# A change to a kernel

A Trainium2 kernel in Tile. Each change is traced through the code before it is run; then its result is given, and at the end why.

## The inputs

From the reference program:

~~~python
D_MODEL = 1024
BATCH = 1
SEQ = 1024
DEPTH = 1
CHUNK = 64
QBLK = 128
N_MIXERS = 4
N_MEM = 256
ATT_HEADS = 16
ATT_HD = D_MODEL // ATT_HEADS
ML_HEADS = 4
ML_DK = D_MODEL // 2 // ML_HEADS
ML_DV = D_MODEL // ML_HEADS
GLA_HEADS = 4
GLA_DK = D_MODEL // 2 // GLA_HEADS
GLA_DV = D_MODEL // GLA_HEADS
GLA_RANK = 16
GLA_TAU = 16.0
XA_HEADS = 4
XA_HD = D_MODEL // XA_HEADS
D_FF = 2816
CONV_W = 3
DN_ALPHA = (2.0 * DEPTH) ** 0.25
DN_BETA = (8.0 * DEPTH) ** -0.25
LN_EPS = 1e-5
RMS_EPS = 1e-6
FOX_F_BIAS = 2.0
ML_F_BIAS = 3.0
SB_IN = 3 * D_MODEL
FOX_IN = 3 * D_MODEL + ATT_HEADS
ML_WIDTHS = [ML_HEADS * ML_DK, ML_HEADS * ML_DK, ML_HEADS * ML_DV, ML_HEADS * ML_DV, ML_HEADS, ML_HEADS]
GLA_WIDTHS = [GLA_HEADS * GLA_DK, GLA_HEADS * GLA_DK, GLA_HEADS * GLA_DV, GLA_HEADS * GLA_DV, GLA_RANK]
kernel_name = 'hybrid_sb_fox_mlstm_gla_trunk'
F32 = jnp.float32
_drawn_inputs = setup_inputs
def setup_inputs(seed: int = 0) -> dict:
    key = jax.random.key(seed)
    ks = iter(jax.random.split(key, 32))
    D = D_MODEL
    n_occ = [len(range(m, DEPTH, N_MIXERS)) for m in range(N_MIXERS)]
    nrm = lambda shape, s: jax.random.normal(next(ks), shape, F32) * s
    return {
        'x': jax.random.normal(next(ks), (BATCH, SEQ, D), F32),
        'mem': jax.random.normal(next(ks), (BATCH, N_MEM, D), F32),
        'ln_g': 1.0 + nrm((DEPTH, 3, D), 0.02),
        'ln_b': nrm((DEPTH, 3, D), 0.02),
        'mix_wo': _dense(next(ks), (DEPTH, D, D), D, DN_BETA),
        'sb_win': _dense(next(ks), (n_occ[0], D, SB_IN), D),
        'fox_win': _dense(next(ks), (n_occ[1], D, FOX_IN), D),
        'fox_bf': FOX_F_BIAS + nrm((n_occ[1], ATT_HEADS), 0.1),
        'ml_win': _dense(next(ks), (n_occ[2], D, sum(ML_WIDTHS)), D),
        'ml_bi': nrm((n_occ[2], ML_HEADS), 0.1),
        'ml_bf': ML_F_BIAS + nrm((n_occ[2], ML_HEADS), 0.1),
        'gla_win': _dense(next(ks), (n_occ[3], D, sum(GLA_WIDTHS)), D),
        'gla_wa2': _dense(next(ks), (n_occ[3], GLA_RANK, GLA_HEADS * GLA_DK), GLA_RANK),
        'gla_ba': nrm((n_occ[3], GLA_HEADS * GLA_DK), 0.1),
        'gla_norm_g': 1.0 + nrm((n_occ[3], GLA_DV), 0.02),
        'xa_wq': _dense(next(ks), (DEPTH, D, D), D),
        'xa_wkv': _dense(next(ks), (DEPTH, D, 2 * D), D),
        'xa_wo': _dense(next(ks), (DEPTH, D, D), D, DN_BETA),
        'ffn_up': _dense(next(ks), (DEPTH, D, 2 * D_FF), D),
        'ffn_conv': _dense(next(ks), (DEPTH, CONV_W, 1, 2 * D_FF), CONV_W),
        'ffn_conv_b': nrm((DEPTH, 2 * D_FF), 0.02),
        'ffn_down': _dense(next(ks), (DEPTH, D_FF, D), D_FF, DN_BETA),
    }
def setup_inputs(seed=0):
    import zlib
    import numpy as np
    out = dict(_drawn_inputs(seed))
    spreads = {}
    factors = {'ffn_conv_b': 6.444}
    for name, (base, spread) in spreads.items():
        noise = np.random.default_rng([zlib.crc32(name.encode()), seed]).standard_normal(out[name].shape)
        drawn = base * np.exp(spread * noise) if base else spread * noise
        out[name] = __import__('jax').numpy.asarray(drawn.astype(out[name].dtype))
    for name, factor in factors.items():
        out[name] = (out[name] * factor).astype(out[name].dtype)
    return out
~~~

## The kernel

This version passes the check below. Parts that the changes do not touch are left out, as marked.

~~~python
from contextlib import ExitStack
import numpy as np
import concourse.bass as bass
import concourse.tile as tile
import concourse.bacc as bacc
from concourse import mybir
from concourse.bass_utils import run_bass_kernel_spmd
from concourse.masks import make_identity
F32 = mybir.dt.float32
R = mybir.dt.float32r
AF = mybir.ActivationFunctionType
ALU = mybir.AluOpType
AX = mybir.AxisListType
PSUM = bass.MemoryType.PSUM
DRAM = bass.MemoryType.DRAM
P = 128
D = 1024
T = 1024
KT = D // P
NTB = T // P
H = 16
M = 256
XH = 4
NFF = 22
ALPHA = 2.0 ** 0.25
EPS = 1e-5
def trunk(ctx, tc, out, xT, xn, memT, wqk, wv, wo, xq, xk, xv, xo, up, cw, dn, lng, lnb):
    nc = tc.nc
    pool = tc.tile_pool
    const = ctx.enter_context(pool(name="const", bufs=1))
    wrawp = ctx.enter_context(pool(name="wraw", bufs=2))
    whlp = ctx.enter_context(pool(name="whl", bufs=2))
    smallp = ctx.enter_context(pool(name="small", bufs=4))
    ps = ctx.enter_context(pool(name="ps", bufs=1, space=PSUM))
    dram = ctx.enter_context(pool(name="dram", bufs=1, space=DRAM))
    ident = const.tile([P, P], F32, name="ident")
    make_identity(nc, ident)
    mhalf = const.tile([P, 1], F32, name="mhalf")
    nc.vector.memset(mhalf, -0.5)
    o_d = [dram.tile([P, KT, P], F32, name=f"o_d{i}") for i in range(NTB)]
    o2_d = [[dram.tile([P, n, P], F32, name=f"o2_d{i}_{n}") for n in (6, 2)] for i in range(NTB)]
    km_d = [dram.tile([P, M], F32, name=f"km_d{i}") for i in range(KT)]
    vm_d = dram.tile([P, 2, D], F32, name="vm_d")
    h1_d = [dram.tile([P, D], F32, name=f"h1_d{i}") for i in range(NTB)]
    h2_d = [dram.tile([P, D], F32, name=f"h2_d{i}") for i in range(NTB)]
    def acc_tile(shape=(P, 512), name="acc"):
        return ps.tile(list(shape), F32, name=name, tag="acc", bufs=2)
    def pv_tile(shape=(P, 512), name="pv"):
        return ps.tile(list(shape), F32, name=name, tag="pv", bufs=2)
    def z_tile(shape=(P, 512), name="z"):
        return ps.tile(list(shape), F32, name=name, tag="z", bufs=2)
    def tp_tile(shape=(P, 512), name="tp"):
        return ps.tile(list(shape), F32, name=name, tag="tp", bufs=2)
    def split(src, hi, lo, eng_hi="act", eng_lo="dve"):
        if eng_hi == "act":
            nc.scalar.copy(out=hi, in_=src)
        elif eng_hi == "dve":
            nc.vector.tensor_copy(out=hi, in_=src)
        else:
            nc.gpsimd.tensor_scalar(out=hi, in0=src, scalar1=1.0, scalar2=0.0, op0=ALU.mult, op1=ALU.add)
        if eng_lo == "dve":
            nc.vector.tensor_tensor(out=lo, in0=src, in1=hi.bitcast(F32), op=ALU.subtract)
        else:
            nc.gpsimd.tensor_tensor(out=lo, in0=src, in1=hi.bitcast(F32), op=ALU.subtract)
    def load_w(src, eng_hi="pool", eng_lo="pool", dst=None, raw=None):
        if raw is None:
            raw = wrawp.tile([P, 1024], F32, name="wraw")
        nc.sync.dma_start(out=raw, in_=src)
        if dst is None:
            hl = whlp.tile([P, 2, 1024], R, name="whl")
        else:
            hl = dst
        split(raw, hl[:, 0], hl[:, 1], eng_hi, eng_lo)
        return hl
    def mm3(o, lh, ll, rh, rl, first, last):
        nc.tensor.matmul(o, lhsT=lh, rhs=rh, start=first, stop=False)
        nc.tensor.matmul(o, lhsT=lh, rhs=rl, start=False, stop=False)
        nc.tensor.matmul(o, lhsT=ll, rhs=rh, start=False, stop=last)
    xTc = ExitStack()
    xTp = xTc.enter_context(pool(name="xTp", bufs=1, side="right"))
    att_c = ExitStack()
    att = att_c.enter_context(pool(name="att", bufs=1))
    att2 = att_c.enter_context(pool(name="att2", bufs=1))
    att3_c = ExitStack()
    att3 = att3_c.enter_context(pool(name="att3", bufs=1))
    xh = xTp.tile([P, KT, T], R, name="xh")
    xl = xTp.tile([P, KT, T], R, name="xl")
    def halves():
        return ((n, slice(512 * n, 512 * n + 512)) for n in range(2))
    def qk_tiles(h):
        return [(att2 if h % 2 else att3).tile([P, T], R, name=f"{n}{h % 2}") for n in ("q1", "q2", "k1")]
    def evacuate(acc, n=512):
        pj = att.tile([P, 512], F32, name="pj", bufs=3)
        nc.scalar.copy(out=pj[:, :n], in_=acc)
        return pj[:, :n]
    def qk_out(qk, acc, ns):
        q1, q2, k1 = qk
        pj = evacuate(acc)
        for dst, r in ((q1, slice(0, 64)), (k1, slice(64, 128))):
            nc.scalar.copy(out=dst[r, ns], in_=pj[r])
        nc.gpsimd.tensor_tensor(out=q1[64:128, ns], in0=pj[0:64], in1=q1[0:64, ns].bitcast(F32), op=ALU.subtract)
        nc.gpsimd.tensor_tensor(out=k1[0:64, ns], in0=pj[64:128], in1=k1[64:128, ns].bitcast(F32), op=ALU.subtract)
        nc.sync.dma_start(out=q2[0:64, ns].bitcast(F32), in_=q1[64:128, ns].bitcast(F32))
        nc.sync.dma_start(out=q2[64:128, ns].bitcast(F32), in_=q1[0:64, ns].bitcast(F32))
    def v_out(pair, acc, n):
        vst, vend = pair
        vT = att.tile([P, 514], F32, name="vT", bufs=2)
# ... lines 108 to 111 left out
        nc.scalar.copy(out=vT[:, 2:514], in_=acc)
        nc.scalar.copy(out=vend[:, 4 * n:4 * n + 4], in_=vT[:, 129:514:P])
        dv = att.tile([P, 512], F32, name="pj", bufs=3)
# ... lines 115 to 120 left out
    CHUNK = 512
    def proj_part(w, acc, kt, ns):
        mm3(acc, w[:, 0, kt], w[:, 1, kt], xh[:, kt, ns], xl[:, kt, ns], kt == 0, kt == KT - 1)
    def weights(src):
        raw = wrawp.tile([P, 1024], F32, name="wraw")
        nc.sync.dma_start(out=raw, in_=src)
        hl = whlp.tile([P, 2, 1024], R, name="whl")
        for c in range(0, 1024, CHUNK):
            split(raw[:, c:c + CHUNK], hl[:, 0, c:c + CHUNK], hl[:, 1, c:c + CHUNK], "pool", "pool")
        return hl.rearrange("p a (k m) -> p a k m", k=KT)
    def vst_tile(pr):
        p = att2 if pr % 2 else att3
        return p.tile([P, KT, 2, 128], R, name=f"vst{pr % 2}"), p.tile([P, NTB], F32, name=f"vend{pr % 2}")
    heads = {}
    pairs = {}
# ... lines 136 to 159 left out
    def z_piece(h, i, sig):
        q1, q2, k1 = heads[h]
        tb = slice(P * i, P * i + P)
        S = P * (i + 1)
# ... lines 164 to 173 left out
    def t_piece(sigs, d, b0):
        last = b0 == 2 * d
        slots = [(b0, 0), (b0, 1)] + ([(b0 + 1, 1)] if last else [(b0 + 1, 0), (b0 + 1, 1)])
        wT = att.tile([P, 2, 4, P], R, name="wT", bufs=4)
        tp = tp_tile((P, 4, P))
        for k, (j, u) in enumerate(slots):
            nc.tensor.transpose(out=tp[:, k], in_=sigs[2 * d + u][:, P * j:P * j + P], identity=ident)
        k = len(slots)
        split(tp[:, :k], wT[:, 0, :k], wT[:, 1, :k])
        return wT
    def pv_piece(h, d, b0, wT, pv):
        vst, hh = pairs[h // 2][0], h % 2
        for j in (b0, b0 + 1):
            last = j == 2 * d + 1
            sl = slice(2, 3) if last else slice(2 * (j - b0), 2 * (j - b0) + 2)
            o = pv[:, int(last):]
            if last:
                nc.tensor.matmul(o[0:64], lhsT=vst[:, j, hh, 0:64], rhs=wT[:, 1, sl], start=False, stop=False)
            nc.tensor.matmul(o, lhsT=vst[:, j, hh], rhs=wT[:, 0, sl], start=j == 0, stop=last)
            if not last:
                nc.tensor.matmul(o[0:64], lhsT=vst[:, j, hh, 0:64], rhs=wT[:, 1, sl], start=False, stop=False)
    def o_piece(h, d, pv):
        r = slice(64 * (h % 2), 64 * (h % 2) + 64)
        if h % 2 == 0 and d == 3:
            state["oT"] = att.tile([P, NTB, P], F32, name="oT", bufs=2)
        vend = pairs[h // 2][1]
        t1 = att.tile([P, 2, P], F32, name="pv1", bufs=2)
# ... lines 201 to 207 left out
    ATT_PE = 0.109 * 36 * 2 + 0.218 * 20
    LEAD = -5
    LAG = 3
    def attention(others):
        seq = [(h, q) for h in range(H) for q in (((3, 0), (2, 1)) if h < H - 1 else ((2, 1), (0, 3)))]
        clock = {"t": 0.0, "n": 0}
        pend = []
        def spend(dt):
            clock["t"] += dt
            if clock["t"] > (H - 1) * ATT_PE:
                return
            while clock["n"] < LEAD + 24 * clock["t"] / ATT_PE:
                clock["n"] += 1
                next(others, None)
        def z_steps(h, quad, sigs):
            while h not in ready:
                next(others)
                clock["n"] += 1
            sig = att.tile([P, 18 * P], F32, name="sig", bufs=2)
            c = 0
            for d in quad:
                for i in (2 * d, 2 * d + 1):
                    sigs[i] = sig[:, c:c + P * (i + 1)]
                    c += P * (i + 1)
                    z_piece(h, i, sigs[i])
                    yield 0.109 * (i + 1)
        def flush():
            h, d, b0, wT, pv = pend.pop(0)
            pv_piece(h, d, b0, wT, pv)
            if b0 == 2 * d:
                o_piece(h, d, pv)
            return 0.436
        def t_steps(h, quad, sigs):
            for d in quad:
                pv = None
                for b0 in range(0, 2 * d + 2, 2):
                    wT = t_piece(sigs, d, b0)
                    yield 0.109 * (4 if b0 < 2 * d else 3)
                    if pv is None:
                        pv = pv_tile((P, 2, P), name="pv")
                    pend.append((h, d, b0, wT, pv))
                    if len(pend) > LAG:
                        yield flush()
# ... lines 251 to 275 left out
    wts = []
    def mem_steps():
        mp = mem_c.enter_context(pool(name="memp", bufs=1, side="right", reuse_waits="tile"))
        wop = mem_c.enter_context(pool(name="wop", bufs=1, side="right", reuse_waits="tile"))
        state["rp"] = mem_c.enter_context(pool(name="rp", bufs=2, side="right", reuse_waits="tile"))
        mh = mp.tile([P, KT, M], R, name="mh")
        ml = mp.tile([P, KT, M], R, name="ml")
        for k4 in range(2):
            mraw = wrawp.tile([P, 4, M], F32, name="wraw")
# ... lines 285 to 287 left out
        for n, ns in halves():
            accs = [acc_tile(name="vacc") for m in range(2)]
            for k2 in range(KT // 2):
                w = load_w(xv[n, k2], "act", "pool", raw=mp.tile([P, 1024], F32, name="xraw", bufs=2)).rearrange("p a (k m) -> p a k m", k=2)
# ... lines 292 to 299 left out
        for dq in range(KT):
            w = load_w(xk[dq], "pool", "pool", raw=mp.tile([P, 1024], F32, name="xraw", bufs=2)).rearrange("p a (k m) -> p a k m", k=KT)
            wts.append(load_w(wo[dq], "act", "dve", wop.tile([P, 2, D], R, name=f"wo{dq}")))
# ... lines 303 to 308 left out
    def other_steps():
        yield from proj_steps()
        xTc.close()
        while not state["att3 done"]:
            yield
        att3_c.close()
        yield from mem_steps()
    heads[0], heads[1], pairs[0], pairs[1] = qk_tiles(0), qk_tiles(1), vst_tile(0), vst_tile(1)
    w0, wv0 = [], []
    for k2 in range(KT // 2):
        for src, lst in ((wqk[0], w0), (wv[0], wv0)):
            cs = slice(2 * P * k2, 2 * P * k2 + 2 * P)
            if k2 == 0:
                lst += [wrawp.tile([P, 1024], F32, name="wraw"), whlp.tile([P, 2, 1024], R, name="whl")]
            nc.sync.dma_start(out=lst[0][:, cs], in_=src[:, cs])
            split(lst[0][:, cs], lst[1][:, 0, cs], lst[1][:, 1, cs], "pool", "pool")
        for kt in (2 * k2, 2 * k2 + 1):
            xr = att.tile([P, 18 * P], F32, name="sig", bufs=2)
# ... lines 327 to 336 left out
    for n, ns in halves():
        qk_out(heads[0], accs[n], ns)
    for n, ns in halves():
# ... lines 340 to 343 left out
    for _ in others:
        pass
    def load_ln(p, n):
        g = p.tile([P, D], F32, name="lng", bufs=1)
        b = p.tile([P, D], F32, name="lnb", bufs=1)
        nc.sync.dma_start(out=g, in_=lng[n:n + 1].broadcast_to([P, D]))
        nc.sync.dma_start(out=b, in_=lnb[n:n + 1].broadcast_to([P, D]))
        return g, b
    def layer_norm(r, g, b, spread=False):
        st = smallp.tile([P, 2, 6], F32, name="st")
        for c in range(2):
            nc.vector.bn_stats(out=st[:, c], in_=r[c])
        mv = smallp.tile([P, 2], F32, name="mv")
        nc.vector.bn_aggr(out=mv, in_=st)
        rs = smallp.tile([P, 1], F32, name="rs")
        nc.vector.tensor_scalar(out=rs, in0=mv[:, 1:2], scalar1=EPS, scalar2=None, op0=ALU.add)
        nc.gpsimd.tensor_tensor(out=rs, in0=rs, in1=mhalf, op=ALU.pow)
        if spread:
            nm = smallp.tile([P, 1], F32, name="nm")
            nc.vector.scalar_tensor_tensor(out=nm, in0=mv[:, 0:1], scalar=-1.0, in1=rs, op0=ALU.mult, op1=ALU.mult)
            for c in range(2):
                cs = slice(512 * c, 512 * c + 512)
                nc.scalar.activation(out=r[c], in_=r[c], func=AF.Identity, scale=rs, bias=nm)
                nc.gpsimd.tensor_tensor(out=r[c], in0=r[c], in1=g[:, cs], op=ALU.mult)
                nc.vector.tensor_tensor(out=r[c], in0=r[c], in1=b[:, cs], op=ALU.add)
            return
        for c in range(2):
            cs = slice(512 * c, 512 * c + 512)
            nc.vector.scalar_tensor_tensor(out=r[c], in0=r[c], scalar=mv[:, 0:1], in1=g[:, cs],
                                           op0=ALU.subtract, op1=ALU.mult)
            nc.vector.scalar_tensor_tensor(out=r[c], in0=r[c], scalar=rs, in1=b[:, cs],
                                           op0=ALU.mult, op1=ALU.add)
    def out_ln(k, i, src, wts, res, rp, gb, dst_d, evac):
        ob = wrawp.tile([P, KT, P], F32, name="wraw")
        obhl = whlp.tile([P, 2, KT, P], R, name="whl")
        k0 = 0
        for part in src[i] if isinstance(src[i], list) else [src[i]]:
            ks = slice(k0, k0 + part.shape[1])
            k0 = ks.stop
            (nc.sync if src is o2_d and ks.start else nc.scalar).dma_start(out=ob[:, ks], in_=part)
            split(ob[:, ks], obhl[:, 0, ks], obhl[:, 1, ks])
        r = [rp.tile([P, 512], F32, name=f"r{n}") for n in range(2)]
        for n in range(2):
            nc.scalar.dma_start(out=r[n], in_=res[i][:, 512 * n:512 * n + 512])
        accs = [(pv_tile if k % 2 else acc_tile)(name="yacc") for n in range(2)]
        for kt in range(KT):
            for n in range(2):
                ns = slice(512 * n, 512 * n + 512)
                mm3(accs[n], obhl[:, 0, kt], obhl[:, 1, kt], wts[kt][:, 0, ns], wts[kt][:, 1, ns],
                    kt == 0, kt == KT - 1)
        for n in range(2):
            nc.vector.scalar_tensor_tensor(out=r[n], in0=r[n], scalar=ALPHA, in1=accs[n],
                                           op0=ALU.mult, op1=ALU.add)
        layer_norm(r, *gb)
        for c in range(2):
            nc.sync.dma_start(out=dst_d[i][:, 512 * c:512 * c + 512], in_=r[c])
            tp = tp_tile((P, 4, P))
            for b in range(4):
                nc.tensor.transpose(out=tp[:, b], in_=r[c][:, P * b:P * b + P], identity=ident)
            evac(i, c, tp)
    att_c.close()
    h1c = ExitStack()
    h1p = h1c.enter_context(pool(name="h1p", bufs=1, reuse_waits="tile"))
    h1h = h1p.tile([P, KT, T], R, name="h1h")
    h1l = h1p.tile([P, KT, T], R, name="h1l")
    def h1_evac(i, c, tp):
        split(tp, h1h[:, 4 * c:4 * c + 4, P * i:P * i + P], h1l[:, 4 * c:4 * c + 4, P * i:P * i + P])
    with ExitStack() as c1:
        lnp = c1.enter_context(pool(name="ln1", bufs=1, side="right", reuse_waits="tile"))
        gb = load_ln(lnp, 0)
        for k, i in enumerate((4, 5, 2, 3, 0, 1, 6, 7)):
            out_ln(k, i, o_d, wts, xn, state["rp"], gb, h1_d, h1_evac)
    mem_c.close()
    wo2c = ExitStack()
    wo2p = wo2c.enter_context(pool(name="wo2p", bufs=1, side="right", reuse_waits="tile"))
    wts2 = [wo2p.tile([P, 2, D], R, name=f"wo2{kt}") for kt in range(KT)]
    with ExitStack() as c2:
        xp = c2.enter_context(pool(name="xp", bufs=2, side="right", reuse_waits="tile"))
        for hd in range(XH):
            kraw = xp.tile([P, 2, M], F32, name="kraw", bufs=1)
            for d in range(2):
                nc.sync.dma_start(out=kraw[:, d], in_=km_d[2 * hd + d])
            vraw = xp.tile([P, 2, M], F32, name="vraw", bufs=1)
            nc.sync.dma_start(out=vraw, in_=vm_d[:, :, M * hd:M * hd + M])
            kh = xp.tile([P, 2, 2, M], R, name="kh", bufs=1)
            vh = xp.tile([P, 2, 2, M], R, name="vh", bufs=1)
# ... lines 430 to 435 left out
            for th in range(2):
                ts = slice(512 * th, 512 * th + 512)
                q2 = xp.tile([P, 2, 2, 512], R, name="q2T")
# ... lines 439 to 444 left out
                pT = xp.tile([P, 2, 2, 512], R, name="pT")
                for b in range(4):
# ... lines 447 to 450 left out
                    nm = smallp.tile([P, 1], F32, name="nm")
                    nc.vector.reduce_max(out=nm, in_=s, axis=AX.X)
                    nc.vector.tensor_scalar(out=nm, in0=nm, scalar1=-1.0 / 16.0, scalar2=None, op0=ALU.mult)
                    p = xp.tile([P, M], F32, name="p", bufs=4)
                    sm = smallp.tile([P, 1], F32, name="sm")
                    nc.scalar.activation(out=p, in_=s, func=AF.Exp, bias=nm, scale=1.0 / 16.0, accum_out=sm)
                    nc.vector.reciprocal(out=sm, in_=sm)
                    nc.vector.tensor_scalar(out=p, in0=p, scalar1=sm, scalar2=None, op0=ALU.mult)
                    tp = tp_tile((P, 2, P), name="tpp")
                    for m in range(2):
                        nc.tensor.transpose(out=tp[:, m], in_=p[:, P * m:P * m + P], identity=ident)
                    split(tp, pT[:, 0, :, bs], pT[:, 1, :, bs])
                for d in range(2):
                    acc = pv_tile(name="o2acc")
                    for m in range(2):
                        vs = slice(P * d, P * d + P)
                        mm3(acc, vh[:, 0, m, vs], vh[:, 1, m, vs], pT[:, 0, m], pT[:, 1, m], m == 0, m == 1)
                    o2 = xp.tile([P, 4, P], F32, name="o2")
                    nc.scalar.copy(out=o2, in_=acc.rearrange("p (a b) -> p a b", a=4))
                    for b in range(4):
                        dst = o2_d[4 * th + b][hd == XH - 1]
                        nc.sync.dma_start(out=dst[:, (2 * hd + d) % 6], in_=o2[:, b])
    h1c.close()
    b4c = ExitStack()
    b4p = b4c.enter_context(pool(name="b4p", bufs=1, reuse_waits="tile"))
    bs = {n: b4p.tile([P, 2, 4, 512], R, name=f"b_{n}") for n in ("11", "21-11", "22", "12-22")}
    h2c = ExitStack()
    h2p = h2c.enter_context(pool(name="h2p", bufs=1, reuse_waits="tile"))
    h2f = h2p.tile([P, KT, T], F32, name="h2f")
    def h2_evac(i, c, tp):
        th, cs = i // 4, slice(P * (i % 4), P * (i % 4) + P)
        ts = slice(P * i, P * i + P)
        nc.scalar.copy(out=h2f[:, 4 * c:4 * c + 4, ts], in_=tp)
        if c == th:
            d = bs[("11", "22")[th]]
            split(h2f[:, 4 * c:4 * c + 4, ts], d[:, 0, :, cs], d[:, 1, :, cs])
        if c == 1:
            d = bs[("21-11", "12-22")[th]]
            t = lnp.tile([P, 4, P], F32, name="bt", bufs=2)
            x, y = h2f[:, 0:4, ts], h2f[:, 4:8, ts]
            x, y = (x, y) if th else (y, x)
            (nc.vector if i >= NTB - 2 else nc.gpsimd).tensor_tensor(out=t, in0=x, in1=y, op=ALU.subtract)
            split(t, d[:, 0, :, cs], d[:, 1, :, cs])
    def up_raw(c, raws=None):
        if raws is None:
            raw = wrawp.tile([P, 1024], F32, name="wraw")
            nc.sync.dma_start(out=raw, in_=up[c])
            return raw[:, 0:512], raw[:, 512:1024]
        for n in range(2):
            nc.sync.dma_start(out=raws[n], in_=up[c][:, 512 * n:512 * n + 512])
        return raws
    def first_operands(a21, a22, t):
        first = whlp.tile([P, 2, 2, 512], R, name="whl")
        split(a22, first[:, 0, 0], first[:, 0, 1], "act", "pool")
        nc.vector.tensor_tensor(out=t, in0=a21, in1=a22, op=ALU.add)
        split(t, first[:, 1, 0], first[:, 1, 1], "act", "pool")
        return first
    with ExitStack() as c3:
        lnp = c3.enter_context(pool(name="ln2", bufs=1, side="right", reuse_waits="tile"))
        rp = c3.enter_context(pool(name="rp2", bufs=2, side="right", reuse_waits="tile"))
        gb = load_ln(lnp, 1)
        early = []
        for i in range(NTB):
            out_ln(i, i, o2_d, wts2, h1_d, rp, gb, h2_d, h2_evac)
        for ch in (0, NFF):
            raws = [rp.tile([P, 512], F32, name=f"r{n}") for n in range(2)] if early else None
            t = lnp.tile([P, 512], F32, name="wt0", bufs=1)
            early.append(first_operands(*up_raw(ch + 1, raws), t))
    wo2c.close()
    e1c = ExitStack()
    b3p = e1c.enter_context(pool(name="b3p", bufs=1, side="right", reuse_waits="tile"))
    bs.update({n: b3p.tile([P, 2, 4, 512], R, name=f"b_{n}") for n in ("11+22", "11+12", "21+22")})
    e1a = e1c.enter_context(pool(name="e1a", bufs=1, side="right", reuse_waits="tile"))
    def operands(ch):
        a21, a22 = up_raw(ch + 1)
        first = early.pop(0) if early else first_operands(a21, a22, e1a.tile([P, 512], F32, name="wt", bufs=3))
        a11, a12 = up_raw(ch)
        ops = {"22": first[:, 0], "21+22": first[:, 1]}
        for n, x, y, op in (("11", a11, None, None), ("11+12", a11, a12, ALU.add), ("11+22", a11, a22, ALU.add),
                            ("21-11", a21, a11, ALU.subtract), ("12-22", a12, a22, ALU.subtract)):
            d = ops[n] = e1a.tile([P, 2, 512], R, name="ws", bufs=5)
            if y is not None:
                t = e1a.tile([P, 512], F32, name="wt", bufs=3)
                nc.vector.tensor_tensor(out=t, in0=x, in1=y, op=op)
                x = t
            split(x, d[:, 0], d[:, 1], "act", "pool")
        return {n: d.rearrange("p a (k m) -> p a k m", k=4) for n, d in ops.items()}
    def product(o, a, b, first, last):
        for k in range(4):
            mm3(o, a[:, 0, k], a[:, 1, k], b[:, 0, k], b[:, 1, k], first and k == 0, last and k == 3)
    first_ops = operands(0)
    for n, (x, y) in {"11+22": ((0, 0), (1, 1)), "11+12": ((0, 0), (0, 1)), "21+22": ((1, 0), (1, 1))}.items():
        for k in range(4):
            t = e1a.tile([P, 512], F32, name="wt", bufs=3)
            x_, y_ = (h2f[:, 4 * c + k, 512 * th:512 * th + 512] for c, th in (x, y))
            (nc.vector if k < 2 else nc.gpsimd).tensor_tensor(out=t, in0=x_, in1=y_, op=ALU.add)
            split(t, bs[n][:, 0, k], bs[n][:, 1, k])
    h2c.close()
    e1b = e1c.enter_context(pool(name="e1b", bufs=1, side="right", reuse_waits="tile"))
    cws = e1b.tile([P, 2 * NFF, 4], F32, name="cws")
    nc.sync.dma_start(out=cws, in_=cw)
    us = [e1b.tile([P, T + 2], F32, name=f"u{i}") for i in range(4)]
    for u in us:
        nc.vector.memset(u[:, 0:2], 0.0)
    def up_pair(ch, ops, ua, ub):
        h0, h1 = slice(2, 514), slice(514, 1026)
        def saved(o):
            t = e1a.tile([P, 512], F32, name="ms", bufs=4)
            nc.scalar.copy(out=t, in_=o)
            return t
        def combine(out, x, y, op=ALU.add):
            nc.vector.tensor_tensor(out=out, in0=x, in1=y, op=op)
        p = z_tile(name="m4")
        product(p, ops["22"], bs["21-11"], True, True)
        s4 = saved(p)
        q = z_tile(name="m2")
        product(q, ops["21+22"], bs["11"], True, True)
        combine(ub[:, h0], q, s4)
        r = acc_tile(name="m3")
        product(r, ops["11"], bs["12-22"], True, True)
        s3 = saved(r)
        s = pv_tile(name="m5")
        product(s, ops["11+12"], bs["22"], True, True)
        combine(ua[:, h1], s, s3)
        t = tp_tile(name="m1")
        product(t, ops["11+22"], bs["11+22"], True, True)
        combine(s3, t, s3)
        combine(s4, t, s4)
        combine(s3, s3, q, ALU.subtract)
        combine(s4, s4, s, ALU.subtract)
        q = acc_tile(name="m6")
        product(q, ops["21-11"], bs["11+12"], True, True)
        combine(ub[:, h1], q, s3)
        s = pv_tile(name="m7")
        product(s, ops["12-22"], bs["21+22"], True, True)
        combine(ua[:, h0], s, s4)
    def conv(u, ch, cv):
        for th in range(2):
            ts = slice(512 * th, 512 * th + 512)
            nc.scalar.activation(out=cv[:, ts], in_=u[:, 2 + 512 * th:514 + 512 * th], func=AF.Identity,
                                 scale=cws[:, ch, 2:3], bias=cws[:, ch, 3:4])
            for tap in range(2):
                nc.vector.scalar_tensor_tensor(out=cv[:, ts], in0=u[:, tap + 512 * th:tap + 512 * th + 512],
                                               scalar=cws[:, ch, tap:tap + 1], in1=cv[:, ts],
                                               op0=ALU.mult, op1=ALU.add)
    g_d = [dram.tile([P, T], F32, name=f"g_d{j}") for j in range(NFF)]
    for j in range(0, NFF, 2):
        gate = []
        for half in range(2):
            ch = j + NFF * half
            up_pair(ch, operands(ch) if ch else first_ops, *us[2 * half:2 * half + 2])
            for c in range(2):
                cv = e1b.tile([P, T], F32, name=f"cv{2 * half + c}")
                conv(us[2 * half + c], ch + c, cv)
                if half == 0:
                    nc.scalar.activation(out=cv, in_=cv, func=AF.Gelu_apprx_tanh)
                    gate.append(cv)
                else:
                    nc.vector.tensor_tensor(out=cv, in0=gate[c], in1=cv, op=ALU.mult)
                    nc.sync.dma_start(out=g_d[j + c], in_=cv)
    e1c.close()
    b4c.close()
    NH = NFF // 2
    plans = {1: (("11", "22", ALU.add), ("11", "22", ALU.add)),
             2: (("21", "22", ALU.add), ("11",)),
             3: (("11",), ("12", "22", ALU.subtract)),
             4: (("22",), ("21", "11", ALU.subtract)),
             5: (("11", "12", ALU.add), ("22",)),
             6: (("21", "11", ALU.subtract), ("11", "12", ALU.add)),
             7: (("12", "22", ALU.subtract), ("21", "22", ALU.add))}
    with ExitStack() as c4:
        ea = c4.enter_context(pool(name="ea", bufs=1, reuse_waits="tile"))
        ep = c4.enter_context(pool(name="ep", bufs=1, reuse_waits="tile"))
        g_raw = {}
        def g_block(n, kt):
            th, kh = int(n[0]) - 1, int(n[1]) - 1
            if (n, kt) not in g_raw:
                if n == "21":
                    t = ea.tile([P, 512], F32, name="g21", bufs=NH + 2)
                elif n == "11":
                    if kt % 2 == 0:
                        g_raw["pair"] = ep.tile([P, 2, 512], F32, name="g11", bufs=6)
                    t = g_raw["pair"][:, kt % 2]
                else:
                    t = (ea if n == "22" and kt < 4 else ep).tile([P, 512], F32, name=f"g{n}_{kt}")
# ... lines 636 to 639 left out
        def w_blocks(ns, kt):
            ts = {}
            for n in ns:
                if n == "22":
# ... lines 644 to 646 left out
                    t = w_kept[kt] = ea.tile([P, 512], F32, name="g21", bufs=NH + 2)
                else:
                    if not w_free:
                        pair = wrawp.tile([P, 2, 512], F32, name="wraw")
# ... lines 651 to 656 left out
        def operand(plan, blocks, d, lo):
            x = blocks[plan[0]]
            if len(plan) > 1:
                t = ea.tile([P, 512], F32, name="sum", bufs=4)
                nc.vector.tensor_tensor(out=t, in0=x, in1=blocks[plan[1]], op=plan[2])
                x = t
            split(x, d[:, 0], d[:, 1], "act", lo)
        def operands2(ms, kt, a, w):
            need = [sorted({n for m in ms for n in plans[m][s] if isinstance(n, str)}) for s in range(2)]
            gs, ws = {n: g_block(n, kt) for n in need[0]}, w_blocks(need[1], kt)
            for k, m in enumerate(ms):
                operand(plans[m][0], gs, a[k], "dve")
                operand(plans[m][1], ws, w[k], "pool")
        def rows(n):
            th, nh = int(n[0]) - 1, int(n[1]) - 1
            return [(4 * th + b, slice(512 * nh, 512 * nh + 512)) for b in range(4)]
        rs = [ep.tile([P, D], F32, name=f"y{i}") for i in range(NTB)]
        quarters = {n: [rs[i][:, ns] for i, ns in rows(n)] for n in ("11", "12", "21", "22")}
        def residual(n, b):
            i, ns = rows(n)[b]
            t = ea.tile([P, 512], F32, name="sum", bufs=4)
            nc.sync.dma_start(out=t, in_=h2_d[i][:, ns])
            return t
        def plus(n, b, x, y, op=ALU.add, scale=None, eng=None):
            if scale is None:
                (eng or nc.vector).tensor_tensor(out=quarters[n][b], in0=x, in1=y, op=op)
            else:
                nc.vector.scalar_tensor_tensor(out=quarters[n][b], in0=x, scalar=scale, in1=y, op0=ALU.mult, op1=op)
        def finish(i):
            layer_norm((rs[i][:, 0:512], rs[i][:, 512:1024]), *gb, spread=i in (0, 1, 4, 6))
            for n in range(2):
                ns = slice(512 * n, 512 * n + 512)
                (nc.scalar if n else nc.sync).dma_start(out=out[i, :, ns], in_=rs[i][:, ns])
        def down(y, b, a, w, kt):
            bb = slice(P * b, P * b + P)
            mm3(y[b], a[:, 0, bb], a[:, 1, bb], w[:, 0], w[:, 1], kt == 0, kt == NH - 1)
        def operand_tiles():
            a = ea.tile([P, 2, 2, 512], R, name="aop", bufs=3)
            w = whlp.tile([P, 2, 2, 512], R, name="whl")
            return (a[:, 0], a[:, 1]), (w[:, 0], w[:, 1])
        c11, c12, c21, c22 = (quarters[n] for n in ("11", "12", "21", "22"))
        banks = [acc_tile, acc_tile, pv_tile, pv_tile, z_tile, z_tile, tp_tile, tp_tile]
        for ms in ((2, 4), (6, 1)):
# ... lines 700 to 714 left out
            for b in range(4):
# ... lines 716 to 718 left out
                else:
                    t = ep.tile([P, 512], F32, name="h2r", bufs=4)
# ... lines 721 to 724 left out
        gb = load_ln(ep, 2)
        LATE = 4
        LN_AT = [(5, 2), (5, 6), (5, 10), (7, 3)]
        for n, m in enumerate((3, 5, 7)):
            y = [f(name="y") for f in banks[4 * (n % 2):4 * (n % 2) + 4]]
            late = []
            for kt in range(NH):
# ... lines 732 to 735 left out
                else:
                    if kt == NH - 2:
                        a = ea.tile([P, 2, 2, 512], R, name="aop", bufs=3)
                    at = a[:, kt - NH + 2] if kt >= NH - 2 else ep.tile([P, 2, 512], R, name="g11", bufs=6)
                    wt = ep.tile([P, 2, 512], R, name="g11", bufs=6)
# ... lines 741 to 753 left out
            for b in range(4):
# ... lines 755 to 759 left out
                elif m == 5:
                    t = ep.tile([P, 512], F32, name="h2r", bufs=4)
# ... lines 762 to 767 left out
def kernel(**inputs):
# ... lines 769 to 772 left out
    def cols(w, m):
        n = w.shape[1] // m
        return w.reshape(KT, P, n, m).transpose(2, 1, 0, 3)
# ... lines 776 to 795 left out
    aps = {k: nc.dram_tensor(f"in_{k}", v.shape, F32, kind="ExternalInput").ap() for k, v in arrays.items()}
    out = nc.dram_tensor("out_0_dram", (NTB, P, D), F32, kind="ExternalOutput").ap()
# ... lines 798 to 802 left out
~~~

## The check

Each version is built for the chip and then run in the instruction-level simulator with its race detector on. The run must end, and the outputs must be finite and agree with the reference within bounds. A version can fail by a data race, a semaphore race, a deadlock, NaN or inf, wrong values, a read of memory that it has not written, or a refusal by the build. The simulator fills memory that was never written with NaN and refuses most reads of bytes that still belong to an earlier tile. Tile gives a tile its slot at its first write; tiles of one tag take their slots in the order in which the code first writes them, while other ready work may be reordered; a deadlock over slots is found when the kernel is built.

## Change 1, to the kernel above

~~~diff
--- before.py
+++ after.py
@@ -72,10 +72,10 @@
             hl = dst
         split(raw, hl[:, 0], hl[:, 1], eng_hi, eng_lo)
         return hl
-    def mm3(o, lh, ll, rh, rl, first, last):
-        nc.tensor.matmul(o, lhsT=lh, rhs=rh, start=first, stop=False)
-        nc.tensor.matmul(o, lhsT=lh, rhs=rl, start=False, stop=False)
-        nc.tensor.matmul(o, lhsT=ll, rhs=rh, start=False, stop=last)
+    def mm3(o, lh, ll, rh, rl, first, last, more=False):
+        nc.tensor.matmul(o, lhsT=lh, rhs=rh, start=first, stop=False, skip_group_check=more)
+        nc.tensor.matmul(o, lhsT=lh, rhs=rl, start=False, stop=False, skip_group_check=more)
+        nc.tensor.matmul(o, lhsT=ll, rhs=rh, start=False, stop=last, skip_group_check=more)
     xTc = ExitStack()
     xTp = xTc.enter_context(pool(name="xTp", bufs=1, side="right"))
     att_c = ExitStack()
@@ -373,7 +373,7 @@
                                            op0=ALU.subtract, op1=ALU.mult)
             nc.vector.scalar_tensor_tensor(out=r[c], in0=r[c], scalar=rs, in1=b[:, cs],
                                            op0=ALU.mult, op1=ALU.add)
-    def out_ln(k, i, src, wts, res, rp, gb, dst_d, evac):
+    def out_ln(k, i, src, wts, res, rp, gb, dst_d, evac, meanwhile=None):
         ob = wrawp.tile([P, KT, P], F32, name="wraw")
         obhl = whlp.tile([P, 2, KT, P], R, name="whl")
         k0 = 0
@@ -391,6 +391,8 @@
                 ns = slice(512 * n, 512 * n + 512)
                 mm3(accs[n], obhl[:, 0, kt], obhl[:, 1, kt], wts[kt][:, 0, ns], wts[kt][:, 1, ns],
                     kt == 0, kt == KT - 1)
+        if meanwhile:
+            meanwhile()
         for n in range(2):
             nc.vector.scalar_tensor_tensor(out=r[n], in0=r[n], scalar=ALPHA, in1=accs[n],
                                            op0=ALU.mult, op1=ALU.add)
@@ -473,7 +475,7 @@
     h1c.close()
     b4c = ExitStack()
     b4p = b4c.enter_context(pool(name="b4p", bufs=1, reuse_waits="tile"))
-    bs = {n: b4p.tile([P, 2, 4, 512], R, name=f"b_{n}") for n in ("11", "21-11", "22", "12-22")}
+    bs = {n: b4p.tile([P, 2, 4, 512], R, name=f"b_{n}") for n in ("11", "21", "22", "t3")}
     h2c = ExitStack()
     h2p = h2c.enter_context(pool(name="h2p", bufs=1, reuse_waits="tile"))
     h2f = h2p.tile([P, KT, T], F32, name="h2f")
@@ -481,70 +483,103 @@
         th, cs = i // 4, slice(P * (i % 4), P * (i % 4) + P)
         ts = slice(P * i, P * i + P)
         nc.scalar.copy(out=h2f[:, 4 * c:4 * c + 4, ts], in_=tp)
-        if c == th:
-            d = bs[("11", "22")[th]]
+        if th == 0 or c == 1:
+            d = bs["22" if th else ("11", "21")[c]]
             split(h2f[:, 4 * c:4 * c + 4, ts], d[:, 0, :, cs], d[:, 1, :, cs])
-        if c == 1:
-            d = bs[("21-11", "12-22")[th]]
+        if th == 1 and c == 1:
+            d = bs["t3"]
             t = lnp.tile([P, 4, P], F32, name="bt", bufs=2)
-            x, y = h2f[:, 0:4, ts], h2f[:, 4:8, ts]
-            x, y = (x, y) if th else (y, x)
-            (nc.vector if i >= NTB - 2 else nc.gpsimd).tensor_tensor(out=t, in0=x, in1=y, op=ALU.subtract)
+            (nc.vector if i >= NTB - 2 else nc.gpsimd).tensor_tensor(
+                out=t, in0=h2f[:, 4:8, ts], in1=h2f[:, 0:4, ts], op=ALU.subtract)
             split(t, d[:, 0, :, cs], d[:, 1, :, cs])
-    def up_raw(c, raws=None):
-        if raws is None:
-            raw = wrawp.tile([P, 1024], F32, name="wraw")
-            nc.sync.dma_start(out=raw, in_=up[c])
-            return raw[:, 0:512], raw[:, 512:1024]
-        for n in range(2):
-            nc.sync.dma_start(out=raws[n], in_=up[c][:, 512 * n:512 * n + 512])
-        return raws
-    def first_operands(a21, a22, t):
-        first = whlp.tile([P, 2, 2, 512], R, name="whl")
-        split(a22, first[:, 0, 0], first[:, 0, 1], "act", "pool")
-        nc.vector.tensor_tensor(out=t, in0=a21, in1=a22, op=ALU.add)
-        split(t, first[:, 1, 0], first[:, 1, 1], "act", "pool")
-        return first
+    e1c = ExitStack()
+    e1 = {}
+    def ksplit(d):
+        return d.rearrange("p a (k m) -> p a k m", k=4)
+    class Pair:
+        def __init__(self, p):
+            self.ch, self.half, self.j = seq[p]
+            self.ops, self.sums, self.raws = {}, {}, {}
+        def block(self, n):
+            c = int(n[0]) - 1
+            if c not in self.raws:
+                self.raws[c] = (e1["a"].tile([P, 1024], F32, name="wr", bufs=2) if c else
+                                wrawp.tile([P, 1024], F32, name="wraw"))
+                nc.sync.dma_start(out=self.raws[c], in_=up[self.ch + c])
+            f = int(n[1]) - 1
+            return self.raws[c][:, 512 * f:512 * f + 512]
+        def sum(self, n):
+            if n[0] != "s":
+                return self.block(n)
+            if n not in self.sums:
+                x, y, op = {"s1": ("21", "22", ALU.add), "s2": ("s1", "11", ALU.subtract),
+                            "s3": ("11", "21", ALU.subtract), "s4": ("12", "s2", ALU.subtract)}[n]
+                x, y = self.sum(x), self.sum(y)
+                t = self.sums[n] = e1["a"].tile([P, 512], F32, name="wt", bufs=3)
+                nc.vector.tensor_tensor(out=t, in0=x, in1=y, op=op)
+            return self.sums[n]
+        def factor(self, *ns):
+            for n in ns:
+                if n == "11":
+                    self.block("11")
+                    w = whlp.tile([P, 2, 1024], R, name="whl")
+                    split(self.raws[0], w[:, 0], w[:, 1], "act", "pool")
+                    self.ops["11"], self.ops["12"] = ksplit(w[:, :, 0:512]), ksplit(w[:, :, 512:1024])
+                else:
+                    x = self.sum(n)
+                    d = e1["a"].tile([P, 2, 512], R, name="ws", bufs=4)
+                    split(x, d[:, 0], d[:, 1], "act", "pool" if n in ("22", "s3") else "dve")
+                    self.ops[n] = ksplit(d)
+        def product(self, bank, n, b, first):
+            w, x = self.ops[n], bs[b]
+            for k in range(4):
+                mm3(bank, w[:, 0, k], w[:, 1, k], x[:, 0, k], x[:, 1, k], first and k == 0, k == 3, not first)
+    seq = [(j + NFF * half, half, j) for j in range(0, NFF, 2) for half in range(2)]
+    H0, H1 = slice(2, 514), slice(514, 1026)
+    def combine(out, x, y, op=ALU.add):
+        nc.vector.tensor_tensor(out=out, in0=x, in1=y, op=op)
+    def new_ms():
+        return e1["a"].tile([P, 512], F32, name="ms", bufs=4)
+    def saved(o):
+        t = new_ms()
+        nc.scalar.copy(out=t, in_=o)
+        return t
+    def early1(w):
+        w.factor("11")
+        w.a = z_tile(name="ma")
+        w.product(w.a, "11", "11", True)
+        w.s1 = saved(w.a)
+        w.product(w.a, "12", "21", False)
+    def early2(w):
+        w.factor("s4", "s3")
+        w.c, w.b = pv_tile(name="mc"), acc_tile(name="mb")
+        w.product(w.c, "s4", "22", True)
+        w.d = saved(w.c)
+        w.product(w.b, "s3", "t3", True)
+        combine(w.d, w.d, w.b, ALU.subtract)
+    pairs = [Pair(p) for p in range(len(seq))]
+    def first_products():
+        wo2c.close()
+        e1["a"] = e1c.enter_context(pool(name="e1a", bufs=1, side="right", reuse_waits="tile"))
+        for p in range(2):
+            early1(pairs[p])
     with ExitStack() as c3:
-        lnp = c3.enter_context(pool(name="ln2", bufs=1, side="right", reuse_waits="tile"))
-        rp = c3.enter_context(pool(name="rp2", bufs=2, side="right", reuse_waits="tile"))
+        lnp = c3.enter_context(pool(name="ln2", bufs=1, reuse_waits="tile"))
+        rp = c3.enter_context(pool(name="rp2", bufs=2, reuse_waits="tile"))
         gb = load_ln(lnp, 1)
-        early = []
         for i in range(NTB):
-            out_ln(i, i, o2_d, wts2, h1_d, rp, gb, h2_d, h2_evac)
-        for ch in (0, NFF):
-            raws = [rp.tile([P, 512], F32, name=f"r{n}") for n in range(2)] if early else None
-            t = lnp.tile([P, 512], F32, name="wt0", bufs=1)
-            early.append(first_operands(*up_raw(ch + 1, raws), t))
-    wo2c.close()
-    e1c = ExitStack()
+            out_ln(i, i, o2_d, wts2, h1_d, rp, gb, h2_d, h2_evac, first_products if i == NTB - 1 else None)
     b3p = e1c.enter_context(pool(name="b3p", bufs=1, side="right", reuse_waits="tile"))
-    bs.update({n: b3p.tile([P, 2, 4, 512], R, name=f"b_{n}") for n in ("11+22", "11+12", "21+22")})
-    e1a = e1c.enter_context(pool(name="e1a", bufs=1, side="right", reuse_waits="tile"))
-    def operands(ch):
-        a21, a22 = up_raw(ch + 1)
-        first = early.pop(0) if early else first_operands(a21, a22, e1a.tile([P, 512], F32, name="wt", bufs=3))
-        a11, a12 = up_raw(ch)
-        ops = {"22": first[:, 0], "21+22": first[:, 1]}
-        for n, x, y, op in (("11", a11, None, None), ("11+12", a11, a12, ALU.add), ("11+22", a11, a22, ALU.add),
-                            ("21-11", a21, a11, ALU.subtract), ("12-22", a12, a22, ALU.subtract)):
-            d = ops[n] = e1a.tile([P, 2, 512], R, name="ws", bufs=5)
-            if y is not None:
-                t = e1a.tile([P, 512], F32, name="wt", bufs=3)
-                nc.vector.tensor_tensor(out=t, in0=x, in1=y, op=op)
-                x = t
-            split(x, d[:, 0], d[:, 1], "act", "pool")
-        return {n: d.rearrange("p a (k m) -> p a k m", k=4) for n, d in ops.items()}
-    def product(o, a, b, first, last):
-        for k in range(4):
-            mm3(o, a[:, 0, k], a[:, 1, k], b[:, 0, k], b[:, 1, k], first and k == 0, last and k == 3)
-    first_ops = operands(0)
-    for n, (x, y) in {"11+22": ((0, 0), (1, 1)), "11+12": ((0, 0), (0, 1)), "21+22": ((1, 0), (1, 1))}.items():
-        for k in range(4):
-            t = e1a.tile([P, 512], F32, name="wt", bufs=3)
-            x_, y_ = (h2f[:, 4 * c + k, 512 * th:512 * th + 512] for c, th in (x, y))
-            (nc.vector if k < 2 else nc.gpsimd).tensor_tensor(out=t, in0=x_, in1=y_, op=ALU.add)
-            split(t, bs[n][:, 0, k], bs[n][:, 1, k])
+    bs.update({n: b3p.tile([P, 2, 4, 512], R, name=f"b_{n}") for n in ("t2", "t1", "t4")})
+    for p in range(2):
+        early2(pairs[p])
+    for k in range(4):
+        lo, hi = (slice(512 * th, 512 * th + 512) for th in range(2))
+        b11, b21, b12, b22 = h2f[:, k, lo], h2f[:, 4 + k, lo], h2f[:, k, hi], h2f[:, 4 + k, hi]
+        ts = [e1["a"].tile([P, 512], F32, name="wt", bufs=3) for _ in range(3)]
+        for t, n, x, y in ((ts[0], "t1", b12, b11), (ts[1], "t2", b22, ts[0]), (ts[2], "t4", b21, ts[1])):
+            nc.vector.tensor_tensor(out=t, in0=x, in1=y, op=ALU.subtract)
+            split(t, bs[n][:, 0, k], bs[n][:, 1, k], "act", "pool" if n == "t4" else "dve")
     h2c.close()
     e1b = e1c.enter_context(pool(name="e1b", bufs=1, side="right", reuse_waits="tile"))
     cws = e1b.tile([P, 2 * NFF, 4], F32, name="cws")
@@ -552,62 +587,78 @@
     us = [e1b.tile([P, T + 2], F32, name=f"u{i}") for i in range(4)]
     for u in us:
         nc.vector.memset(u[:, 0:2], 0.0)
-    def up_pair(ch, ops, ua, ub):
-        h0, h1 = slice(2, 514), slice(514, 1026)
-        def saved(o):
-            t = e1a.tile([P, 512], F32, name="ms", bufs=4)
-            nc.scalar.copy(out=t, in_=o)
-            return t
-        def combine(out, x, y, op=ALU.add):
-            nc.vector.tensor_tensor(out=out, in0=x, in1=y, op=op)
-        p = z_tile(name="m4")
-        product(p, ops["22"], bs["21-11"], True, True)
-        s4 = saved(p)
-        q = z_tile(name="m2")
-        product(q, ops["21+22"], bs["11"], True, True)
-        combine(ub[:, h0], q, s4)
-        r = acc_tile(name="m3")
-        product(r, ops["11"], bs["12-22"], True, True)
-        s3 = saved(r)
-        s = pv_tile(name="m5")
-        product(s, ops["11+12"], bs["22"], True, True)
-        combine(ua[:, h1], s, s3)
-        t = tp_tile(name="m1")
-        product(t, ops["11+22"], bs["11+22"], True, True)
-        combine(s3, t, s3)
-        combine(s4, t, s4)
-        combine(s3, s3, q, ALU.subtract)
-        combine(s4, s4, s, ALU.subtract)
-        q = acc_tile(name="m6")
-        product(q, ops["21-11"], bs["11+12"], True, True)
-        combine(ub[:, h1], q, s3)
-        s = pv_tile(name="m7")
-        product(s, ops["12-22"], bs["21+22"], True, True)
-        combine(ua[:, h0], s, s4)
+    g_d = [dram.tile([P, T], F32, name=f"g_d{j}") for j in range(NFF)]
+    gate = [None, None]
     def conv(u, ch, cv):
-        for th in range(2):
-            ts = slice(512 * th, 512 * th + 512)
-            nc.scalar.activation(out=cv[:, ts], in_=u[:, 2 + 512 * th:514 + 512 * th], func=AF.Identity,
-                                 scale=cws[:, ch, 2:3], bias=cws[:, ch, 3:4])
-            for tap in range(2):
-                nc.vector.scalar_tensor_tensor(out=cv[:, ts], in0=u[:, tap + 512 * th:tap + 512 * th + 512],
-                                               scalar=cws[:, ch, tap:tap + 1], in1=cv[:, ts],
-                                               op0=ALU.mult, op1=ALU.add)
-    g_d = [dram.tile([P, T], F32, name=f"g_d{j}") for j in range(NFF)]
-    for j in range(0, NFF, 2):
-        gate = []
-        for half in range(2):
-            ch = j + NFF * half
-            up_pair(ch, operands(ch) if ch else first_ops, *us[2 * half:2 * half + 2])
-            for c in range(2):
-                cv = e1b.tile([P, T], F32, name=f"cv{2 * half + c}")
-                conv(us[2 * half + c], ch + c, cv)
-                if half == 0:
-                    nc.scalar.activation(out=cv, in_=cv, func=AF.Gelu_apprx_tanh)
-                    gate.append(cv)
-                else:
-                    nc.vector.tensor_tensor(out=cv, in0=gate[c], in1=cv, op=ALU.mult)
-                    nc.sync.dma_start(out=g_d[j + c], in_=cv)
+        nc.scalar.activation(out=cv, in_=u[:, 2:2 + T], func=AF.Identity, scale=cws[:, ch, 2:3], bias=cws[:, ch, 3:4])
+        for tap in range(2):
+            nc.vector.scalar_tensor_tensor(out=cv, in0=u[:, tap:tap + T], scalar=cws[:, ch, tap:tap + 1], in1=cv,
+                                           op0=ALU.mult, op1=ALU.add)
+    def gated(w, c):
+        cv = e1b.tile([P, T], F32, name="cv" if w.half else f"gate{c}")
+        conv(us[2 * w.half + c], w.ch + c, cv)
+        if w.half == 0:
+            nc.scalar.activation(out=cv, in_=cv, func=AF.Gelu_apprx_tanh)
+            gate[c] = cv
+        else:
+            nc.vector.tensor_tensor(out=gate[c], in0=gate[c], in1=cv, op=ALU.mult)
+            nc.sync.dma_start(out=g_d[w.j + c], in_=gate[c])
+    def late(w):
+        ua, ub = us[2 * w.half:2 * w.half + 2]
+        w.factor("s2", "s1", "22")
+        nc.scalar.copy(out=ua[:, H0], in_=w.a)
+        w.product(w.b, "s2", "t2", False)
+        combine(ub[:, H1], w.b, w.s1)
+        c = pv_tile(name="mc")
+        w.product(c, "s1", "t1", True)
+        combine(ub[:, H1], c, ub[:, H1])
+        combine(ua[:, H1], ub[:, H1], w.d)
+        w.product(w.b, "22", "t4", False)
+        combine(ub[:, H0], w.b, w.s1)
+        for c in range(2):
+            gated(w, c)
+    def stage1(w):
+        w.a, w.b = z_tile(name="ma"), acc_tile(name="mb")
+        w.product(w.a, "11", "11", True)
+        w.s1 = saved(w.a)
+        w.product(w.b, "s2", "t2", True)
+        w.u2 = new_ms()
+        combine(w.u2, w.b, w.s1)
+        w.factor("s3", "22")
+    def stage2(w, nxt):
+        ua, ub = us[2 * w.half:2 * w.half + 2]
+        w.c = pv_tile(name="mc")
+        w.product(w.c, "s1", "t1", True)
+        nxt and nxt.factor("11")
+        w.product(w.a, "12", "21", False)
+        nc.scalar.copy(out=ua[:, H0], in_=w.a)
+        w.factor("s4")
+        w.product(w.b, "s3", "t3", False)
+        combine(ub[:, H1], w.b, w.s1)
+        combine(ub[:, H1], w.c, ub[:, H1])
+    def stage3(w):
+        ua, ub = us[2 * w.half:2 * w.half + 2]
+        w.product(w.b, "22", "t4", False)
+        combine(ub[:, H0], w.b, w.s1)
+        w.product(w.c, "s4", "22", False)
+        combine(ua[:, H1], w.c, w.u2)
+        for c in (1, 0):
+            gated(w, c)
+    late(pairs[0])
+    late(pairs[1])
+    pairs[2].factor("11", "s2", "s1")
+    stage1(pairs[2])
+    for p in range(2, len(seq) - 1):
+        w, nxt = pairs[p:p + 2]
+        stage2(w, nxt)
+        if p + 1 < len(seq) - 1:
+            nxt.factor("s2", "s1")
+            stage1(nxt)
+        else:
+            early1(nxt)
+        stage3(w)
+    early2(pairs[-1])
+    late(pairs[-1])
     e1c.close()
     b4c.close()
     NH = NFF // 2
~~~

### Trace

1. The hunks in order.
- `mm3` gains `more`, passed as `skip_group_check`.
- `out_ln` gains a `meanwhile` callback between its matmuls and the residual.
- `bs` holds "11", "21", "22", "t3" (four tiles of 16 KiB per partition), and `h2_evac` fills them.
- `operands` and `up_raw` give way to class `Pair`: tags "wr" (2), "wt" (3), "ws" (4), "ms" (4) in pool `e1a`, plus "wraw" and "whl".
- `early1` and `early2` use banks z, pv, acc; `first_products` closes `wo2c` and opens `e1a` on the right inside the last `out_ln`; ln2 and rp2 move left.
- "t1", "t2", "t4" are built in `b3p`.
- `conv` becomes one pass; `gated`, `late`, `stage1` to `stage3` replace `up_pair`.

2. `mm3`/`out_ln`. Is the continued accumulation sound? In `early1`, `w.product(w.a, "11", "11", True)` starts the bank with start=True at k=0, and `w.product(w.a, "12", "21", False)` carries start=False. The Trainium skill's PSUM page states that a matmul without the first flag adds where the bit is set, and that the stop flag has no observable effect. Each group owns its [P, 512] bank, and ScalarE's `saved` read changes no bits. The addition therefore holds.

3. `h2_evac`. Who writes "11" and "21"? For i = 0..3, th = 0, and c = 0 writes "11", c = 1 writes "21", columns 128·i. For i = 4..7, c = 1 writes "22" and "t3" = block(4:8) minus block(0:4). `first_products` runs at i = 7 before that block's evacuation, but `early1` reads only "11" and "21", complete after i = 3. Tile orders those reads behind the writes.

4. Pools. `wo2c.close()` follows all `wts2` matmuls in program order, and `wo2p` is alone on the right. On the left, ln2 and rp2 sit above h2p and leave first at the end of `c3`; `h2c.close()` comes later. The stacks unwind in order.

5. Space after `b3p` opens, in KiB: wraw 8, whl 16, b4p 64, h2p 32, e1a (wr 8, wt 6, ws 16, ms 8) 38, b3p 48: 206, which is 210944 bytes. Adding ident 512, mhalf 32 padded, and the small tiles 4·(64 + 32·4) = 768 gives 212256. The SBUF page gives about 208 KiB usable, 212992. It fits by a few hundred bytes. After `h2c.close()`, e1b takes 704 + 4·4104 + 3·4096 = 29408, under the 32768 released.

6. `early1(pairs[0])` and `early1(pairs[1])`. `factor("11")` takes a wraw tile and a whl tile each. Two of each exist, and both whl halves are consumed inside `early1`. The raw tiles stay live for `early2`; no other wraw is written between. z slots: two `ma` tiles, two slots. "ms": s1 for each pair, then `w.d` for each in `early2`, four in all. Nothing blocks here.

7. `early2(pairs[0])` by hand, tag "wt", bufs=3. `w.factor("s4", "s3")` calls `sum("s4")`, whose operands are "12" and "s2"; `sum("s2")` calls `sum("s1")`. The `wt` tiles are created and first written in this order:
- s1 = 21 + 22: slot 0
- s2 = s1 − 11: slot 1
- s4 = 12 − s2: slot 2
- s3 = 11 − 21: a fourth tile, which needs one of the three slots back.

Which of the three can be released before s3 is written?

8. The cache decides: `if n not in self.sums:` keeps s1 and s2 as tile objects. `late` later runs `w.factor("s2", "s1", "22")` on the same Pair, where `x = self.sum(n)` returns the old tiles and `split(x, d[:, 0], d[:, 1], ...)` reads them. So accessors of s1(p0) and s2(p0) include the splits in `late(pairs[0])`. A release depends on all accessors of a tile, so neither slot is free until those splits have run. s4 is the one tile whose readers all lie in `early2`: its two split instructions. Could s3 take slot 2 instead?

9. If slots may be taken in whatever order they become free, s3(p0) uses slot 2 after s4's split. The step 7 question is then not yet fatal for pair 0, so pair 1 must be followed. `early2(pairs[1])` runs before either `late` and creates s1(p1), s2(p1), s4(p1), s3(p1) under the same tag. At that point s1(p0) and s2(p0) hold two slots until `late(pairs[0])`. s1(p1) can take the third after s3(p0)'s split; it too must live until `late(pairs[1])`. Now three slots hold s1(p0), s2(p0), s1(p1), and s2(p1) has none.

10. Can `late(pairs[0])` run early to free them? Its s2 split writes a new `ws` tile. The tag's first writes go in code order: s4(p0), s3(p0), s4(p1), s3(p1), then s2(p0), s1(p0). The `ws` of s4(p1) needs the `wt` s4(p1), which needs s2(p1), which needs a slot held by s1(p0) or s2(p0), whose release needs the `ws` of s2(p0) or s1(p0), behind s4(p1). The cycle closes: s2(p1) → release of s2(p0) → split in `late` → `ws` order → s4(p1) → s2(p1). Under fixed rotation it closes already at s3(p0). It rests on program lines only, not on timing.

11. More claims on the same tag stand in between: the loop `for k in range(4)` creates twelve more `wt` tiles before `late(pairs[0])`, each needing a slot. Moreover `late(pairs[0])` multiplies by bs["t2"], which these tiles produce, a second way into the same cycle.

12. Steady loop, briefly. For p = 2: `factor("11", "s2", "s1")` makes s1, s2; `factor("s3", "22")` makes s3; `factor("s4")` makes s4 after s1's last reads (its split and s2), so three slots suffice. "ws" there: s2, s1, s3, 22, then s4 after s2's product in `stage1`. This loop is consistent with its counts. The tail `early2(pairs[-1])` then `late(pairs[-1])` again keeps s1 and s2 alive across s4 and s3; under free choice of slot s3 can follow s4 there.

13. Engines: the new `split` uses act, pool and dve on SBUF, and `combine` reads at most one PSUM operand in every call (`w.d` is SBUF). Widened `conv` ops stay in SBUF, [P, 1024]. `gated` at half 1 reads `gate[c]` written at half 0. No illegal operand appears.

14. Weighing. Space closes narrowly, PSUM accumulation closes, and the operand checks close. The one finding is the `wt` slots: s1 and s2 of the first two pairs cached over later tiles of a three-slot tag, with the freeing reads ordered behind the tiles that wait. It holds on every schedule, and slot deadlocks are found at build. The forecast is a deadlock before any value is computed.

Verdict before the run: it deadlocks (chance of passing: 4 in 100).

### Result

The version deadlocked.

~~~text
DeadlockException: Deadlock detected!
Tile wr_9512 (needed by I-9513, InstDMACopy from kernel.py::508) is waiting for a slot of tag 'wr' (without tag= or offset=, a tile's tag is its name) of pool 'e1a' (bufs=2); all of that tag's slots are held by wr_9209, wr_9254.
Tile wraw_9575 (needed by I-9576, InstDMACopy from kernel.py::508) is waiting for a slot of tag 'wraw' (without tag= or offset=, a tile's tag is its name) of pool 'wraw' (bufs=2); all of that tag's slots are held by wraw_9135, wraw_9507.
Tile wt_9258 (needed by I-9259, InstTensorTensor from kernel.py::519) is waiting for a slot of tag 'wt' (without tag= or offset=, a tile's tag is its name) of pool 'e1a' (bufs=3); all of that tag's slots are held by wt_9211, wt_9213, wt_9256.
Tile ma_9524 (needed by I-9526, InstMatmult from kernel.py::76) is waiting for a slot of tag 'z' of pool 'ps' (bufs=2); all of that tag's slots are held by ma_9108, ma_9140.
If the tiles on a line above must be live at the same time, raise bufs= for their tag or give some of them another tag.
  line 849, in kernel: with tile.TileContext(nc, schedule_with_timeline_sim=True) as tc, ExitStack() as ctx:
~~~

## Trying a fix

Steps 8 to 10 found it: `wt_9258`, s2 of pair 1, waits while s1 and s2 of pair 0 (`wt_9211`, `wt_9213`) and s1 of pair 1 (`wt_9256`) hold the three slots for `late`. The repair ends those tiles' lives inside `early2`; space forbids more slots.

~~~diff
--- before.py
+++ after.py
@@ -558,4 +558,5 @@
         w.product(w.b, "s3", "t3", True)
         combine(w.d, w.d, w.b, ALU.subtract)
+        w.sums.clear()
     pairs = [Pair(p) for p in range(len(seq))]
     def first_products():
~~~

With the cache emptied, `late` rebuilds s1 and s2 from the raw blocks, so every `wt` tile's readers precede the claim on its slot, the twelve tiles of the t loop included. The `wraw` tiles of pairs 0 and 1 now live until `late`; two slots hold them, and pair 2 claims one afterwards. No bytes are added. The narrow space total and the steady loop's `ws` order, where 22 of the next pair waits for `stage3`, remain the risks. Chance of passing: 80 in 100.

The patched version passed the check.

The run confirms that dropping the cached sums lets the build finish and gives values within bounds, and that step 12's steady loop fits its slots; the patched version was not run on a chip. The patch cures the fault and keeps the change. It gives up the reuse of s1 and s2: one addition and one subtraction are repeated in each of pairs 0, 1 and the last, and pair 2's `wraw` load now waits for `late(pairs[0])`. No other place needs mending.

## Why change 1 failed

The deciding rule comes from the check's text: tiles of one tag are first written in code order. A tile's slot returns only after its last reader, and here those readers are splits in `late` whose `ws` outputs stand behind a waiting pair's. Before the change `operands` cached no sum: each `wt` tile was split before the next one was created, so no reader lay behind a later claim.

On a chip. The build stops while the instructions are being ordered, so no program exists and nothing reaches a chip.

The trace in hindsight. Steps 8 to 10 decided it: the run of the patched version confirms that ending the cached sums inside `early2` breaks their cycle.

One claim about the cause is false. Step 11 calls the t2 product "a second way into the same cycle"; the two slots that pair 0's sums hold are freed by the splits in `late(pairs[0])`, in `w.factor("s2", "s1", "22")`, which come before that product and do not read t2. Its twelve tiles recount correctly.

The first result likely settles step 10's doubt, "Under fixed rotation it closes already at s3(p0)": if the third holder is pair 1's s1, as the order of the ids suggests, pair 0's s3 had already passed.

Step 5 recounts to 212256 bytes, a few hundred under the limit. Its 29408 for `e1b` leaves the `u` tiles unpadded; with the 32-byte padding that it gives `mhalf` it is 29504, still under 32768. Step 5's total also assumes that the left-out lines add no tile to `const` or `small`; that the patched version built bears out only that the space suffices.

To carry over. When a change caches computed tiles in an object and reads them again in a later phase, count the tiles of that tag live across every other object handled in between against `bufs`. Then check whether the reads that would free them stand behind the waiting claim, through the write order of another tag, as here, or through a value that the waiting tile feeds.
